# Modulated block: state-space scan, pooling mixer and gated feed-forward, with states

A Trainium2 kernel in Tile, and a series of changes to it. Each change is traced through the code, then its result is given.

The kernel runs one modulated block over 288 token columns: 256 of one sequence and eight short sequences of four. Weights stream from `wflat` through rings of slots handled by `_W`; `split` cuts those of the main projections into an F32R high and low part, and `mm3` accumulates three products per tile in PSUM. `operand` stores activations with even tokens in the first half of a tile and odd tokens in the second, and `turns` restores token order when a matmul streams them. Generators such as `ada_visits`, `conv_group` and `state_units` are advanced between the main matmuls, some by `pull`, so that modulation, convolution, scan and state work overlaps the projections. Dependencies recorded per tile, slot counts per tag and explicit program-order pins order the engines.

## The inputs

The reference program's inputs, by name, type and shape:

~~~text
x_prompt: float32 [1, 256, 2048]
x_sample: float32 [8, 4, 2048]
c_prompt: float32 [1, 2048]
c_sample: float32 [8, 2048]
state_pool: float32 [1, 8, 15, 512]
state_conv: float32 [1, 8, 3, 2560]
state_ssm: float32 [1, 8, 24, 64, 128]
state_ffn: float32 [1, 8, 2, 5504]
norm1: float32 [1, 2048]
norm2: float32 [1, 2048]
w_ada: float32 [1, 2048, 12288]
b_ada: float32 [1, 12288]
w_in: float32 [1, 2048, 4632]
pool_w: float32 [1, 4, 128, 128]
pool_scale: float32 [1, 512]
conv_w: float32 [1, 4, 2560]
conv_b: float32 [1, 2560]
dt_bias: float32 [1, 24]
a_log: float32 [1, 24]
d_skip: float32 [1, 24]
ssd_norm: float32 [1, 1536]
w_out: float32 [1, 2048, 2048]
w_up: float32 [1, 2048, 11008]
ffn_conv_w: float32 [1, 3, 5504]
ffn_conv_b: float32 [1, 5504]
w_down: float32 [1, 5504, 2048]
norm_f: float32 [2048]
~~~

## The kernel

This version passes the check below. Parts that the changes do not touch are left out, as marked.

~~~python
from collections import deque
from contextlib import ExitStack, contextmanager, nullcontext
import numpy as np
import concourse.bacc as _bacc
import concourse.bass as bass
import concourse.tile as _tile
from concourse import mybir
from concourse._compat import with_exitstack
from concourse.bass_utils import run_bass_kernel_spmd as _run
F32 = mybir.dt.float32
F32R = mybir.dt.float32r
AF = mybir.ActivationFunctionType
ALU = mybir.AluOpType
PSUM = bass.MemoryType.PSUM
P = 128
D = 2048
KT = D // P
NP = 256
NB, NL = 8, 4
NS = NB * NL
N = NP + NS
NC9 = 1 + NB
FT = 43
DFF = FT * P
NH = 24
HG = 6
G6 = HG * 64
XT = 20
PERM = [t for g in range(4) for t in (3 * g, 3 * g + 1, 3 * g + 2, 12 + g, 16 + g)]
UEARLY = [3, 2]
ULATE = [1, 0]
ZEARLY = 2
ET = XT + len(UEARLY) + 3 * ZEARLY
EPS = 1e-6
WU = (14, 2, 2, 2, 4)
RAW0, RAW1, RAWA, RAW2 = 8, 4, 4, 4
RAW3 = 4, 5
AH = 17
SPLIT0, SPLIT1, SPLIT2 = 1, 2, 2
YK = 2
AQ = (4, 4, 4, 4, 8, 8)
BLOCKS = [((0, 1), (0, 28)), ((1, 1), (0, 16)), ((1, 3), (16, 28)), ((2, 2), (0, 16)),
          ((4, 4), (0, 28)), ((8, 4), (0, 28)), ((12, 4), (0, 28))]
VIS = ([14], [1, 9], [2, 6, 10], [4], [9, 20], [9, 20], [])
TP = 0.4
TV, TL = 2.0, 2.8
GB = 4
VA = (5.01 / 28, 11.01 / 62, 0.42)
AK, AO = 2, 4
KQ = 4
RB1, RB2, RB3 = 1.0, 1.0, 1.0
TK = 5
GA = 4
XM = (0, 2, 5, 9)
SM0 = 10
YC = [(0, 1, 0), (1, 1, 0), (2, 2, 0), (6, 2, 1), (4, 2, 0), (8, 2, 0), (10, 2, 0), (12, 2, 1), (14, 2, 0)]
HB = [(0, 3), (3, 3), (6, 2)]
KGROUPS = [(0, 1), (1, 1), (2, 2), (4, 4), (8, 4), (12, 4)]
MIXK = list(range(4, KT)) + UEARLY + ULATE
NZ = 12
TW = (5, 3)
FK = 3
DGROUPS = [(0, 15), (15, 14), (29, 14)]
RAWC = 1024
CW = 3 + NP + NB * 7
CV = CW - 3
DTW = 32 + 24
K_ID, K_S4, K_S2, V_N1, V_BADA = 0, 128, 129, 193, 209
NE = 305
V_N2, V_NF, V_CW, V_CB, V_SN, V_PS, V_FW, V_FB, V_D, V_DTB, V_AL = 0, 16, 32, 112, 132, 144, 148, 277, 320, 332, 333
K_TRI, K_BT4, K_BO4, K_SEL, K_MLO, K_MHI, K_BM4, K_RC = 334, 590, 718, 846, 878, 879, 880, 888
NV = 952
def _xbc_chunks(bi):
    (k0, gk), (a, b) = BLOCKS[bi]
    mper = RAWC // (gk * P)
    cuts = [a, *([4, 8] if bi == 0 else []), *range(a + (12 if bi == 0 else mper), b, mper), b]
    return [(list(range(k0, k0 + gk)), list(range(m, n))) for m, n in zip(cuts, cuts[1:])]
def _need_order():
# ... lines 79 to 81 left out
    for bi, ((_, gk), (a, b)) in enumerate(BLOCKS[:-1]):
        chunks = {ms[0]: ci for ci, (_, ms) in enumerate(_xbc_chunks(bi))}
        for i, m in enumerate(range(a, b)):
            if m in chunks and (bi or chunks[m] > 1):
                need.append((t - TL, ("xbc", bi, chunks[m])))
            t += TP * gk
            if i in VIS[bi]:
                gi, q = next(visits)
                need += [(t, ("ada", gi, q + j)) for j in range(AQ[gi])]
                t += TV * AQ[gi] / 4
    assert next(visits, None) is None
    return [key for _, key in sorted(need, key=lambda e: e[0])]
class _Stream:
    def __init__(self):
        self.items = {}
        self.size = 0
        self.order = []
    def add(self, key, cols):
        self.items[key] = (self.size, cols)
        self.order.append(key)
        self.size += P * cols
def _wide(part):
    return (KT - KQ) * P // 4 if part == 4 else D // 4
def _halves(nk):
    return [(0, 8), (8, nk - 8)]
def _stream():
    s = _Stream()
    def tile(key, nk):
        for h, (_, n) in enumerate(_halves(nk)):
            s.add(key + (h,), n * P)
# ... lines 112 to 139 left out
_STREAM = _stream()
@with_exitstack
def kernel_body(ctx: ExitStack, tc, ins, outs):
    nc = tc.nc
    S = _STREAM
    wflat = ins["wflat"]
    kp = ctx.enter_context(tc.tile_pool(name="kp", bufs=1))
    pm = ctx.enter_context(tc.tile_pool(name="pm", bufs=3, space=PSUM))
    px = ctx.enter_context(tc.tile_pool(name="px", bufs=4, space=PSUM))
    pa = ctx.enter_context(tc.tile_pool(name="pa", bufs=1, space=PSUM))
    def shift(pool, nbytes):
        pool.tile([P, nbytes // 4], F32, name="shift")
    def aux(name):
        return px.tile([P, 512], F32, tag="aux", name=name)
    ct = kp.tile([P, KT, NC9], F32, tag="asb", name="ct")
    nc.scalar.dma_start(ct, ins["c"])
    early = kp.tile([P, NE], F32, name="early")
    vec = kp.tile([P, NV], F32, name="vec")
# ... lines 158 to 162 left out
    ones = kp.tile([P, P], F32, name="ones")
    nc.vector.memset(ones, 1.0)
    epst = kp.tile([P, 1], F32, name="epst")
    nc.vector.memset(epst, EPS)
    warm = kp.tile([P, 1], F32, name="warm")
    s4 = kp.tile([P, 1], F32, name="s4")
# ... lines 169 to 171 left out
    scp = kp.tile([P, 1], F32, name="scp")
    ada = kp.tile([P, 6, KT, NC9], F32, name="ada")
    amul = kp.tile([P, 2, KT, NC9], F32, name="amul")
    bada = early[:, V_BADA:V_BADA + 96].rearrange("p (a k) -> p a k", a=6)
    sc_c = kp.tile([P, KT, 32], F32, name="sc_c")
# ... lines 177 to 180 left out
    def in_order(*engines):
        traced = nc.cur_bb.bb.instructions
        n0 = len(traced)
        yield
        prev = {}
        for i in list(traced[n0:]):
            if i.engine in engines:
                if i.engine in prev:
                    tc.add_manual_dep(i, prev[i.engine].name, mybir.DependencyInfo(
                        mybir.DependencyClass.NoSync, mybir.DependencyReason.DATA), reason="in_order")
                prev[i.engine] = i
    wps = aux("warm")
    def warm_pe(n, rhs=None):
        for _ in range(n):
            nc.tensor.matmul(wps[:, :P], ones, ones if rhs is None else rhs, start=True, stop=True)
    def turns(ap):
        return ap.rearrange("p (a n) -> p n a", a=2)
    def pairs(ap):
        return ap.rearrange("p (n a) -> p a n", a=2)
    def halves(ap):
        return ap.rearrange("p (a n) -> p a n", a=2)
    def operand(hi, lo, src, scale=None):
        v, o, r = pairs(src), halves(hi), halves(lo)
        if scale is None:
            nc.scalar.copy(o, v)
            nc.vector.tensor_tensor(r, v, o.bitcast(F32), ALU.subtract)
        else:
            nc.scalar.activation(o, v, AF.Identity, scale=scale)
            nc.vector.scalar_tensor_tensor(out=r, in0=v, scalar=scale, in1=o.bitcast(F32), op0=ALU.mult,
                                           op1=ALU.subtract)
    xhi = [None]
    xlo = [None]
    def new_operand(name):
        xhi[0] = [kp.tile([P, N], F32R, tag="xhi", name=f"{name}h{k}", bufs=KT) for k in range(KT)]
        xlo[0] = [kp.tile([P, N], F32R, tag="xlo", name=f"{name}l{k}", bufs=KT) for k in range(KT)]
    def col_sums(ps, src, rhs, first, last):
        for c, a in enumerate((0, P, N - P)):
            nc.tensor.matmul(ps[:, c:c + 1], src[:, a:a + P], rhs, start=first and c == 0, stop=last,
                             skip_group_check=True)
    def rstd_of(ps, n, name, keep=True, mid=None, later=False, twice=False):
        r3 = kp.tile([P, 3], F32, tag="r3", name="r3" + name)
        nc.scalar.activation(r3, ps[:, 0:3], AF.Sqrt, bias=epst[:, 0:1], scale=1.0 / n)
        nc.vector.reciprocal(r3, r3)
        if mid:
            mid()
        def spread():
            pb = aux("pb" + name)
            for c, a in enumerate((0, P, N - P)):
                n0 = max(a, c * P)
                nc.tensor.matmul(pb[:, n0:a + P], r3[:, c:c + 1].to_broadcast([P, P]), ident[:, n0 - a:],
                                 start=True, stop=True)
            return pb[:, :N]
        pb = spread()
        if not keep:
            return pb, None
        src = spread() if twice else pb
        r = kp.tile([P, N], F32, tag="rstd", name=name)
        if later:
            return pb, lambda: (nc.scalar.copy(r, src), r)[1]
        nc.scalar.copy(r, src)
        return pb, r
    wp = [None]
    def load(key, ring="raw", eng=nc.sync):
        off, cols = S.items[key]
        t = wp[0].tile([P, RAWC], F32, tag=ring, name="raw_" + "_".join(map(str, key)))
        eng.dma_start(t[:, :cols], wflat[off:off + P * cols].rearrange("(p n) -> p n", p=P))
        return t
    queue = deque(_need_order())
    ahead = {}
    nloads = [0]
    def top_up():
        while queue and nloads[0] - min((n for n, _ in ahead.values()), default=nloads[0]) < RAW0 + RAW1 + RAWA:
            key = queue.popleft()
            ahead[key] = (nloads[0], load(key))
            nloads[0] += 1
    def fetch(key):
        return ahead.pop(key)[1]
    def split_steps(raw, a, n, name):
        hi = wp[0].tile([P, RAWC], F32R, tag="whi", name="whi_" + name)
        yield nc.scalar.copy(hi[:, :n], raw[:, a:a + n])
        lo = wp[0].tile([P, RAWC], F32R, tag="wlo", name="wlo_" + name)
        yield hi, lo, nc.vector.tensor_tensor(lo[:, :n], raw[:, a:a + n], hi[:, :n].bitcast(F32), ALU.subtract)
    def split(raw, a, n, name, urgent=True, pin=False):
        with tc.high_priority() if urgent else nullcontext():
            cast, (hi, lo, rest) = split_steps(raw, a, n, name)
        if pin:
            tc.keep_in_program_order(cast)
            tc.keep_in_program_order(rest)
        return hi, lo
    def mm3(ps, whi, wlo, c, bh, bl, first, last, n=P):
        w = slice(c * n, c * n + n)
        bh, bl = turns(bh), turns(bl)
        nc.tensor.matmul(ps, whi[:, w], bh, start=first, stop=False)
        nc.tensor.matmul(ps, whi[:, w], bl, start=False, stop=False)
        nc.tensor.matmul(ps, wlo[:, w], bh, start=False, stop=last)
    def mm3_by_kind(outs_, whi, wlo, bh, bl, first, last):
        with in_order(nc.tensor.engine):
            for w, b, f, e in ((whi, bh, first, False), (wlo, bh, False, False), (whi, bl, False, last)):
                for c, ps in enumerate(outs_):
                    nc.tensor.matmul(ps[:, :N], w[:, c * P:c * P + P], turns(b), start=f, stop=e)
    ready = {}
    def project_units(key, nk, opnd=None, order=None):
        name = "_".join(map(str, key))
        ps = pm.tile([P, 512], F32, tag="mm", name="mm_" + name)
        for h, (k0, n) in enumerate(_halves(nk)):
            hi, lo = ready.pop(key + (h,), None) or split(load(key + (h,)), 0, n * P, f"{name}_{h}")
            for i in range(n):
                k = k0 + i
                ko = order[k] if order else k
                bh, bl = (xhi[0][ko], xlo[0][ko]) if opnd is None else opnd(k)
                mm3(ps[:, :N], hi, lo, i, bh, bl, k == 0, k == nk - 1)
                if k % YK == YK - 1 or k == nk - 1:
                    yield ps
    def project(key, nk, opnd=None, order=None):
        for ps in project_units(key, nk, opnd, order):
            pass
        return ps
    def ada_sb(ps, nb, name, r=P):
        asb = kp.tile([P, 512], F32, tag="asb", name="asb_" + name)
        nc.scalar.copy(asb[0:r, :nb], ps[0:r, :nb])
        return asb
    def ada_tr(asb, nb, name, r=P):
        pt = aux("adat_" + name)
        for i in range(nb // P):
            nc.tensor.transpose(pt[:, i * r:(i + 1) * r], asb[0:r, i * P:(i + 1) * P], ident[0:r, 0:r])
        return pt
    def ada_scale(which, part, norm, k0, gk):
        nc.vector.scalar_tensor_tensor(
            out=amul[:, which, k0:k0 + gk, :], in0=ada[:, part, k0:k0 + gk, :], scalar=1.0,
            in1=norm[:, k0:k0 + gk].unsqueeze(2).to_broadcast([P, gk, NC9]),
            op0=ALU.add, op1=ALU.mult)
    def ada_group_units(gi):
# ... lines 313 to 317 left out
        ps = pa.tile([P, 512], F32, tag="ada", name=f"adag{gi}")
# ... lines 319 to 342 left out
        if gk == 1:
# ... lines 344 to 348 left out
            if gi == 0:
                warm_pe(WU[4], asb[:, 0:P])
                yield
        else:
            pt = ada_tr(ada_sb(ps, nb, f"g{gi}", r), nb, f"g{gi}", r)
        if gi == 0:
            nc.vector.tensor_scalar(amul[:, 0, 0, :], pt[:, 32:32 + NC9], scp, early[:, V_N1:V_N1 + 1],
                                    ALU.add, ALU.mult)
            nc.vector.tensor_scalar(ada[:, 0, 0, :], pt[:, 0:NC9], bada[:, 0, 0:1], None, ALU.add)
            return
        for i in range(nb // P):
            o = ada[:, 0:2, k0:k0 + gk, :].rearrange("p a (b i) c -> p a b i c", b=nj // 2)[:, :, :, i, :]
            b = bada[:, 0:2, k0:k0 + gk].rearrange("p a (b i) -> p a b i", b=nj // 2)[:, :, :, i]
            src = pt[:, i * r:(i + 1) * r].rearrange("p (a b c) -> p a b c", a=2, b=nj // 2)[:, :, :, 0:NC9]
            nc.vector.tensor_tensor(o, src, b.unsqueeze(3).to_broadcast([P, 2, nj // 2, NC9]), ALU.add)
        ada_scale(0, 1, early[:, V_N1:V_N1 + KT], k0, gk)
    def whole(ps, chunks, step, pin, begun=0, w=512):
        n = 0
        for k, h, raw in chunks[::-1]:
            for j in (2 * h, 2 * h + 1):
                with tc.high_priority() if n else nullcontext():
                    i = nc.tensor.matmul(ps[32 * j:32 * j + 32, :w], sc_c[:, k, :],
                                         raw[:, w * (j % 2):w * (j % 2) + w], start=not begun and k == step - 1,
                                         stop=k == KT - step, tile_position=(0, 32 * j))
                if n or pin:
                    tc.keep_in_program_order(i)
                n += 1
    def ada_visits(parts, step, ps=None, begun=0, apart=False, own=None):
        plan = [(part, k0) for part in parts for k0 in range(begun, KT, step)]
        ahead, end, done = [], None, [0]
        def chunks(v):
            part, k0 = plan[v]
            for k in range(k0, k0 + step):
                for h in range(2):
                    eng = nc.sync if own is None or done[0] < own else nc.gpsimd
                    ahead.append((k, h, load(("adap", part, k, h), "rawa", eng)))
                    done[0] += 1
                    if apart:
                        yield
            for _ in range(1 if apart else 3):
                yield
        yield from chunks(0)
        for v, (part, k0) in enumerate(plan):
            if end:
                ada_end(*end)
                end = None
            if k0 == 0:
                ps = pa.tile([P, 512], F32, tag="ada", name=f"adap{part}")
            whole(ps, ahead, step, True, begun, _wide(part))
            ahead.clear()
            if k0 + step == KT:
                end = part, ada_sb(ps, _wide(part), f"p{part}")
            yield
            if v + 1 < len(plan):
                yield from chunks(v + 1)
        ada_end(*end)
        yield
    def ada_end(part, asb):
        w = _wide(part)
        n = w // P
        pt = ada_tr(asb, w, f"p{part}")
        with tc.high_priority():
            nc.vector.tensor_tensor(ada[:, part, 0:4 * n].rearrange("p (j i) c -> p i j c", j=4),
                                    pt[:, :w].rearrange("p (i j c) -> p i j c", i=n, j=4)[:, :, :, 0:NC9],
                                    bada[:, part, 0:4 * n].rearrange("p (j i) -> p i j", j=4).unsqueeze(3)
                                    .to_broadcast([P, n, 4, NC9]), ALU.add)
        if part == 4:
            ada_scale(1, 4, vec[:, V_N2:V_N2 + KT], 0, 4 * n)
    def samp(ap):
        return ap.rearrange("p (b l) -> p b l", b=NB)
    def modulate(*args):
        for _ in modulate_steps(*args):
            pass
    def modulate_steps(xv, rstd, which, shp, k0, gk, name, eng=None, act=False):
        h = kp.tile([P, 4, N], F32, tag="hmod", name="h_" + name, bufs=2)
        hv = h[:, :gk, :]
        nc.vector.tensor_tensor(hv, xv,
                                rstd.unsqueeze(1).to_broadcast([P, gk, N]), ALU.mult)
        yield
        for i in range(gk):
            am, sh = amul[:, which, k0 + i, 0:1], ada[:, shp, k0 + i, 0:1]
            if act:
                nc.scalar.activation(h[:, i, 0:NP], h[:, i, 0:NP], AF.Identity, bias=sh, scale=am)
            else:
                nc.vector.tensor_scalar(h[:, i, 0:NP], h[:, i, 0:NP], am, sh, ALU.mult, ALU.add)
        hs = hv[:, :, NP:N].rearrange("p k (b l) -> p k b l", b=NB)
        sa = amul[:, which, k0:k0 + gk, 1:NC9].unsqueeze(3).to_broadcast([P, gk, NB, NL])
        sb = ada[:, shp, k0:k0 + gk, 1:NC9].unsqueeze(3).to_broadcast([P, gk, NB, NL])
        eng = eng or nc.gpsimd
        eng.tensor_tensor(hs, hs, sa, ALU.mult)
# ... lines 439 to 442 left out
    def modulate_direct(xv, rstd, which, shp, k, name, act=False):
        t = kp.tile([P, 4, N], F32, tag="hmod", name="h_" + name, bufs=2)
# ... lines 445 to 463 left out
    class _W:
        def __init__(self):
            self.slots = {"raw": [], "rawa": [], "whi": [], "wlo": []}
            self.i = dict.fromkeys(self.slots, 0)
        def turn(self, ring):
            sl = self.slots[ring]
            r = self.i[ring] % len(sl) if sl else 0
            self.slots[ring], self.i[ring] = sl[r:] + sl[:r], 0
        def add(self, pool, ring, tag, n):
            self.turn(ring)
            self.slots[ring] += [(pool, tag, n)] * n
        def move(self, tag, a, b):
            self.turn(a)
            self.turn(b)
            self.slots[b] += [x for x in self.slots[a] if x[1] == tag]
            self.slots[a] = [x for x in self.slots[a] if x[1] != tag]
        def drop(self, pool):
            for ring in self.slots:
                self.turn(ring)
                self.slots[ring] = [x for x in self.slots[ring] if x[0] is not pool]
        def tile(self, shape, dt, tag, name):
            pool, tag, n = self.slots[tag][self.ix(tag)]
            return pool.tile(shape, dt, tag=tag, name=name, bufs=n)
        def ix(self, ring):
            self.i[ring] += 1
            return (self.i[ring] - 1) % len(self.slots[ring])
    wp[0] = _W()
    w1 = ctx.enter_context(tc.tile_pool(name="w1", bufs=1, side="right"))
# ... lines 492 to 494 left out
    mx = mx_ctx.enter_context(tc.tile_pool(name="mx", bufs=1))
    xa = []
    for q in range(4):
        t = mx.tile([P, 4, N], F32, tag="blk", name=f"xa{q}", bufs=4)
        nc.sync.dma_start(t, ins["x"][:, 4 * q:4 * q + 4, :])
        xa.append(t)
    def xav(k0, gk):
        return xa[k0 // 4][:, k0 % 4:k0 % 4 + gk, :]
    w0_ctx = ExitStack()
    w0 = w0_ctx.enter_context(tc.tile_pool(name="w0", bufs=1))
# ... lines 505 to 508 left out
    cvp = [mx.tile([P, 5, CW], F32, tag="cvp", name=f"cvp{g}", bufs=4) for g in range(4)]
    def cvs(g):
        return cvp[g][:, :, 3 + NP:].rearrange("p m (b l) -> p m b l", l=7)
    cvts = {}
    def cvt(g):
        if g not in cvts:
            cvts[g] = sx[0].tile([P, 5, NS], F32, tag="cvt", name=f"cvt{g}", bufs=2)
        return cvts[g]
    for g in range(4):
        nc.vector.memset(cvp[g][:, :, 0:3], 0.0)
    upp = mx.tile([P, 4, 15 + N], F32, name="upp")
    ups = mx.tile([P, 4, NB, 19], F32, name="ups")
    nc.vector.memset(upp[:, :, 0:15], 0.0)
    new_operand("h1")
    selr = mx.tile([P, 32], F32R, name="selr")
    csr = mx.tile([P, N], F32R, name="csr")
    def late_loads():
        nc.vector.tensor_copy(selr, seli)
        nc.vector.tensor_scalar(csr, vec[:, K_TRI:K_TRI + N], 0.0, None, ALU.mult)
    def late_states():
        nc.sync.dma_start(poolw, ins["pool_w"])
        n = XT * NB * 3
        st = sx[0].tile([P, n + 4 * NB * 15], F32, name="st")
        nc.sync.dma_start(st, ins["st"])
        stc.append(st[:, 0:n].rearrange("p (g m b l) -> p g m b l", g=4, m=5, b=NB))
        nc.gpsimd.tensor_copy(ups.rearrange("p m b l -> p (m b) l")[:, :, 0:15],
                              st[:, n:].rearrange("p (m l) -> p m l", l=15))
    stc = []
    poolw = mx.tile([P, 4, P], F32, name="poolw")
    dtr = {}
    etb = kp.tile([P, NB, NH], F32, name="etb")
    def dt_stage(ps):
        tmp = kp.tile([NH, 4, N], F32, tag="hmod", name="dttmp", bufs=2)
        e, z, w, xb = (tmp[:, i, :] for i in range(4))
        t = sx[0].tile([NH, 2, 3 * P], F32, tag="cf", name="dtt", bufs=2)
# ... lines 544 to 561 left out
        an = sx[0].tile([NH, 1], F32, name="an")
# ... lines 563 to 573 left out
        tok = sx[0].tile([P, 11 * NH], F32, name="tok")
# ... lines 575 to 587 left out
        csd = sx[0].tile([P, 2, 3, NH], F32, name="csd")
# ... lines 589 to 597 left out
        ex = sx[0].tile([P, 2, NH], F32, name="ex")
# ... lines 599 to 602 left out
        dm = sx[0].tile([P, NB, NH], F32, tag="cm", name="dm")
# ... lines 604 to 616 left out
    def xbc_units(bi):
        (_, gk), _ = BLOCKS[bi]
        end = bi + 1 == len(BLOCKS)
        for ci, (ks, ms) in enumerate(_xbc_chunks(bi)):
# ... lines 621 to 624 left out
            if bi + ci == 0:
                begun = [aux(f"xbc0_{m}") if m % 2 else pm.tile([P, 512], F32, tag="mm", name=f"xbc0_{m}")
                         for m in ms]
                mm3_by_kind(begun, hi, lo, xhi[0][0], xlo[0][0], True, gk == 1)
            for b, m in enumerate(ms):
                if begun:
                    ps = begun[b]
                else:
                    ps = (aux(f"xbc{bi}_{m}") if bi < GB and m % 2 else
                          pm.tile([P, 512], F32, tag="mm", name=f"xbc{bi}_{m}"))
# ... lines 635 to 656 left out
    def drain(gen):
        for _ in gen:
            pass
    cfs = {}
    def conv_group(g):
        cf = sx[0].tile([P, 5, CW], F32, tag="cf", name=f"cf{g}", bufs=2)
# ... lines 663 to 678 left out
        ncv = sx[0].tile([P, 5, 27], F32, tag="ncv", name=f"ncv{g}")
# ... lines 680 to 687 left out
    zy = [mx.tile([P, 3, N], F32, name=f"zy{g}") for g in range(ZEARLY)] + [None] * (4 - ZEARLY)
    zdone = {(g, t) for g in range(ZEARLY) for t in range(3)}
    h0t = {}
    ssq = kp.tile([P, N], F32, tag="ssx", name="ssq")
    sbx = kp.tile([P, P + G6], F32, name="sbx")
    def load_h0(g):
        for i, (b0, nb) in enumerate(HB):
            t = mx.tile([P, 3, G6], F32, tag="blk", name=f"h0_{g}_{i}", bufs=4)
            nc.sync.dma_start(t[:, 0:nb, :], ins["h0"][b0:b0 + nb, :, g, :].rearrange("b p n -> p b n"))
            h0t[g, i] = t
    def h0b(g, b):
        return h0t[g, b // 3][:, b % 3, :]
    def bc64(ap):
        return ap.unsqueeze(2).to_broadcast([ap.shape[0], HG, 64])
    def heads(ap):
        return ap.rearrange("p (h q) -> p h q", h=HG)
    def ssd_group(g):
        cf = cfs[g]
        cff = cf.rearrange("p m n -> p (m n)")
        def toks(r, c):
            return cff[:, r * CW + c * P:r * CW + c * P + P]
        hs = slice(HG * g, HG * g + HG)
        dt = dtr["dt"]
        xdt = kp.tile([P, 3, G6], F32, tag="hmod", name=f"xdt{g}", bufs=2)
        xde = kp.tile([P, 3, G6], F32, tag="hmod", name=f"xde{g}", bufs=2)
# ... lines 713 to 719 left out
        bt = sx[0].tile([P, 3, P], F32, tag="bt", name=f"bt{g}")
# ... lines 721 to 729 left out
        cb = sx[0].tile([P, N], F32, tag="cb", name=f"cb{g}")
# ... lines 731 to 735 left out
        s1 = sx[0].tile([P, G6], F32, tag="s1", name=f"s1_{g}")
# ... lines 737 to 739 left out
        hf = sx[0].tile([P, G6], F32, tag="hf", name=f"hf{g}")
# ... lines 741 to 745 left out
        s2 = sx[0].tile([P, G6], F32, tag="s2", name=f"s2_{g}")
# ... lines 747 to 749 left out
        cm = sx[0].tile([P, NB * 36], F32, tag="cm", name=f"cm{g}")
# ... lines 751 to 759 left out
        yo = sx[0].tile([P, G6], F32, tag="yo", name=f"yo{g}")
# ... lines 761 to 765 left out
        def decays(t):
            e = sx[0].tile([P, 2, N], F32, tag="e", name=f"e{g}_{t}", bufs=2)
            ec = sx[0].tile([P, 2, P], F32, tag="ec", name=f"ec{g}_{t}", bufs=2)
# ... lines 769 to 780 left out
        def outputs(t, e, ec):
# ... lines 782 to 802 left out
            sq = kp.tile([P, N], F32, tag="xsq", name=f"ysq{g}_{t}", bufs=2)
# ... lines 804 to 820 left out
    def zy_of(g):
        if zy[g] is None:
            zy[g] = mx.tile([P, 3, N], F32, tag="cvp", name=f"zy{g}", bufs=4)
        return zy[g]
    pout = []
    def pool_units(g):
# ... lines 827 to 829 left out
        for st in range(g + 1):
            tp = kp.tile([P, 15 + NP], F32, tag="xsq", name=f"pp{g}_{st}", bufs=2)
            ts_ = sx[0].tile([P, NB, 19], F32, tag="pools", name=f"pq{g}_{st}", bufs=2)
# ... lines 833 to 837 left out
        if not pout:
            pout.append(mx.tile([P, 4, N], F32, tag="cvp", name="pout", bufs=4))
# ... lines 840 to 853 left out
    def uz_units(m):
        for ps in project_units(("uz", m), KT, order=MIXK if m == ULATE[-1] else None):
            yield
        if m < 4:
            nc.scalar.copy(upp[:, m, 15:15 + NP], ps[:, 0:NP])
            nc.scalar.copy(ups[:, m, :, 15:19], samp(ps[:, NP:N]))
        else:
            g, t = divmod(m - 4, 3)
            nc.scalar.activation(zy_of(g)[:, t, :], ps[:, :N], AF.Silu)
            zdone.add((g, t))
    def chain(*gens):
        for gn in gens:
            yield from gn
    adas = ada_visits((2, 3), AK)
    with in_order(*(e.engine for e in (nc.tensor, nc.scalar, nc.vector))):
# ... lines 869 to 871 left out
        for q in range(4):
            sq = kp.tile([P, 4, N], F32, tag="hmod", name=f"sq{q}", bufs=2)
# ... lines 874 to 885 left out
        sqs = kp.tile([P, N], F32, tag="xsq", name="sqs", bufs=2)
# ... lines 887 to 908 left out
    def next_groups():
        for gi in range(1, len(KGROUPS)):
            k0, gk = KGROUPS[gi]
            yield from ada_group_units(gi)
            drain(mod if gi == 1 else modulate_steps(xav(k0, gk), rstd1, 0, 0, k0, gk, f"g{gi}", None, True))
            yield
    nxt = next_groups()
    conv0 = conv_group(0)
    def zip2(a, b):
        a, b = iter(a), iter(b)
        live = 2
        while live:
            live = 0
            for gn in (a, b):
                try:
                    next(gn)
                    live += 1
                    yield
                except StopIteration:
                    pass
    def h0s(g):
        load_h0(g)
        yield from ()
    def take(gn, n):
        for _ in range(n):
            next(gn)
            yield
# ... lines 936 to 939 left out
    credit = {}
    def pull(gn, rate):
        credit[id(gn)] = credit.get(id(gn), 0.0) + rate
        while credit[id(gn)] >= 1:
            credit[id(gn)] -= 1
            next(gn, None)
    nloads[0] = len(first) + KT // 4
    for bi in range(len(BLOCKS)):
        last = bi + 1 == len(BLOCKS)
        top_up()
        if last:
            wp[0].drop(w0)
            wp[0].move("rawa", "raw", "rawa")
            w0_ctx.close()
            sx[0] = mx_ctx.enter_context(tc.tile_pool(name="sx", bufs=1, reuse_waits="tile"))
            wp[0].add(sx[0], "raw", "raw", 1)
            raw = load(("dt",))[:, :KT * NH].rearrange("p (k h) -> p k h", h=NH)
            wdt = wp[0].tile([P, RAWC], F32R, tag="whi", name="whi_dt")
            with tc.high_priority():
                nc.gpsimd.memset(wdt.bitcast(F32), 0.0)
                both = wdt[:, :DTW * KT].rearrange("p (k c) -> p k c", c=DTW)
                nc.scalar.copy(both[:, :, 0:NH], raw)
                nc.vector.tensor_tensor(both[:, :, 32:32 + NH], raw, both[:, :, 0:NH].bitcast(F32), ALU.subtract)
            ps = pm.tile([P, 512], F32, tag="mm", name="mm_dt")
            for k in range(KT):
                w = wdt[:, DTW * k:DTW * k + P]
                nc.tensor.matmul(ps[:, :N], w, turns(xhi[0][k]), start=k == 0, stop=False)
                nc.tensor.matmul(ps[:, :N], w, turns(xlo[0][k]), start=False, stop=k == KT - 1)
            late_states()
            next(adas)
            dt_stage(ps)
        elif bi == 4:
# ... lines 972 to 974 left out
        for i, m in enumerate(xbc_units(bi)):
            if not last:
                top_up()
                if bi == 0 and i in (3, 7, 13):
                    ci = {3: 2, 7: 3, 13: 4}[i]
                    ready["xbc", 0, ci] = split(fetch(("xbc", 0, ci)), 0, len(_xbc_chunks(0)[ci][1]) * P,
# ... lines 981 to 984 left out
            else:
                pull(back, 0.5 if m < 20 else RB1) if m >= 9 else None
                pull(adas, 4 * VA[0])
    late = {}
    n = 0
    zlast = 3 * (4 - ZEARLY) * KT // YK
    for m in list(range(4 + 3 * ZEARLY, 16)) + ULATE:
        for _ in uz_units(m):
            n += 1
            for gn in late.values():
                pull(gn, 0.5)
            pull(adas, 4 * VA[1])
            pull(back, RB2 if n <= zlast else RB3)
            if n == zlast:
                drain(back)
                back = ssd3
        if m < 4:
            late[m] = pool_units(m)
            next(late[m])
    drain(adas)
    wp[0].move("rawa", "rawa", "raw")
    adas = ada_visits((4,), AO, apart=True, own=RAWA + RAW2 + RAW3[1])
    for h, (_, n) in enumerate(_halves(KT)):
        ready[("out", 0, h)] = split(load(("out", 0, h)), 0, n * P, f"out_0_{h}")
    drain(back)
    npl = kp.tile([P, 4, 135], F32, tag="hmod", name="npl", bufs=2)
    nc.gpsimd.tensor_copy(npl[:, :, 0:15], upp[:, :, NP:15 + NP])
    nc.gpsimd.tensor_copy(npl[:, :, 15:135].rearrange("p g (b l) -> p g b l", b=NB), ups[:, :, :, 4:19])
    nc.gpsimd.dma_start(outs["o_pool"], npl)
    new_operand("mix")
    def mix_pool(g):
        operand(xhi[0][g], xlo[0][g], pout[0][:, g, :])
    for g in range(4):
        for t in range(3):
            k = 4 + 3 * g + t
            gv = vec[:, V_SN + 3 * g + t:V_SN + 3 * g + t + 1]
            operand(xhi[0][k], xlo[0][k], zy[g][:, t, :], gv)
    def out_units(m):
        pz = pm.tile([P, 512], F32, tag="mm", name=f"mm_out_{m}")
        pp = aux(f"mm_outp_{m}")
        for h, (k0, n) in enumerate(_halves(KT)):
            hi, lo = ready.pop(("out", m, h), None) or split(load(("out", m, h)), 0, n * P, f"out_{m}_{h}")
            for i in range(n):
                k = k0 + i
                mm3((pz if k < NZ else pp)[:, :N], hi, lo, i, xhi[0][MIXK[k]], xlo[0][MIXK[k]],
                    k in (0, NZ), k in (NZ - 1, KT - 1))
                if k % YK == YK - 1:
                    yield pz, pp
    out0 = out_units(0)
    for i in range(KT // YK):
# ... lines 1035 to 1039 left out
                mix_pool(g)
        if i == 3:
            psq = aux("ysum")
            col_sums(psq, ssq, ones[:, 0:1], True, True)
            _, rstdy = rstd_of(psq, NH * 64, "rstdy")
    wp[0].drop(sx[0])
    mx_ctx.close()
    ff = ctx.enter_context(tc.tile_pool(name="ff", bufs=1, reuse_waits="tile"))
    w2 = ctx.enter_context(tc.tile_pool(name="w2", bufs=1, reuse_waits="tile", side="right"))
    w3_ctx = ExitStack()
    w3 = w3_ctx.enter_context(tc.tile_pool(name="w3", bufs=1, reuse_waits="tile"))
    x = ff.tile([P, KT, N], F32, name="x")
    NG = 2 + NP + NB * 6
    rt = [kp.tile([P, N], F32, tag="ssx", name="rt2")]
    def residual(ps, part, m):
        nc.vector.scalar_tensor_tensor(out=x[:, m, 0:NP], in0=ps[:, 0:NP], scalar=ada[:, part, m, 0:1],
                                       in1=x[:, m, 0:NP], op0=ALU.mult, op1=ALU.add)
        t = kp.tile([P, NB, NL], F32, tag="rsd", name=f"rs{part}_{m}", bufs=2)
        nc.vector.tensor_tensor(t, samp(ps[:, NP:N]),
                                ada[:, part, m, 1:NC9].unsqueeze(2).to_broadcast([P, NB, NL]), ALU.mult)
        xs = samp(x[:, m, NP:N])
        (nc.vector if m == KT - 1 else nc.gpsimd).tensor_tensor(xs, xs, t, ALU.add)
    def out_norm(pz, m):
        t = ff.tile([P, NG], F32, tag="gc", name=f"oz{m}", bufs=2)[:, :N]
        nc.vector.tensor_tensor(t, pz[:, :N], rstdy, ALU.mult)
        residual(t, 2, m)
    def squares(m, name):
        sq = kp.tile([P, N], F32, tag="xsq", name=f"sq{name}_{m}", bufs=2)
        for c in [slice(0, NP), slice(NP, N)] if m == KT - 1 else [slice(0, N)]:
            nc.scalar.activation(sq[:, c], x[:, m, c], AF.Square)
        if m == 0:
            nc.gpsimd.tensor_copy(rt[0], sq)
        elif m < KT - 1:
            nc.gpsimd.tensor_tensor(rt[0], rt[0], sq, ALU.add)
        else:
            sq_last[0] = sq
        if m == KT - 3:
            nc.scalar.activation(warm, sq[:, 0:1], AF.Sqrt)
    sq_last = [None]
    def final_sum(name, rname, keep=True):
        ps = fsum.pop()
        col_sums(ps, sq_last[0], ones[:, 0:1], False, True)
        return rstd_of(ps, D, rname, keep)
    fsum = []
    def all_but_last(name):
        ps = aux(name)
        fsum.append(ps)
        col_sums(ps, rt[0], ones[:, 0:1], True, False)
    for m in range(16):
        if m in XM:
            sl = slice(4 * XM.index(m), 4 * XM.index(m) + 4)
            nc.sync.dma_start(x[:, sl, :], ins["x"][:, sl, :])
        if m == 1:
            wp[0].move("rawa", "raw", "rawa")
            for ring, tag, n in (("rawa", "raw", RAW2), ("whi", "whi", SPLIT2), ("wlo", "wlo", SPLIT2)):
                wp[0].add(w2, ring, tag, n)
            wp[0].add(w3, "raw", "raw", RAW3[0])
            wp[0].add(w3, "rawa", "rawa", RAW3[1])
        if m == 0:
            out_norm(ps0[0], m)
        else:
            for i, (pz, pp) in enumerate(out_units(m)):
                if m == KT - 1 and i == 5:
                    all_but_last("ssum2")
                if i == NZ // YK - 1:
                    out_norm(pz, m)
                pull(adas, VA[2])
        residual(ps0[1] if m == 0 else pp, 2, m)
        squares(m, "a")
        if m == 14:
            drain(adas)
    for k in range(2):
        ready[("upk", k)] = split(load(("upk", k)), 0, 2 * FK * P, f"upk{k}")
    fill = [load(("adaq", q), "rawa") for q in range(KT // 2)]
    psl = pa.tile([P, 512], F32, tag="ada", name="adaq")
    def fill_in(n):
        for k in range(KT // GA * n, KT // GA * (n + 1)):
            for j in range(4):
                c = 512 * (k % 2) + P * j
                nc.tensor.matmul(psl[32 * j:32 * j + 32, :P], sc_c[:, k, :], fill[k // 2][:, c:c + P],
                                 start=k == 0, stop=k == KT - 1, tile_position=(0, 32 * j))
    def fill_end(asb):
        pt = ada_tr(asb, P, "q")
        nc.vector.tensor_tensor(ada[:, 4, KT - KQ:], pt[:, :P].rearrange("p (j c) -> p j c", j=4)[:, :, 0:NC9],
                                bada[:, 4, KT - KQ:].unsqueeze(2).to_broadcast([P, KQ, NC9]), ALU.add)
        ada_scale(1, 4, vec[:, V_N2:V_N2 + KT], KT - KQ, KQ)
    new_operand("h2")
    def upk(k):
        return split(load(("upk", k)), 0, 2 * FK * P, f"upk{k}", urgent=k > 3)
# ... lines 1129 to 1144 left out
    up0 = [(pm.tile([P, 512], F32, tag="mm", name=f"mm_up{i}") if i < 3 else aux(f"mm_up{i}"))
# ... lines 1146 to 1157 left out
    fa = ctx.enter_context(tc.tile_pool(name="fa", bufs=1, reuse_waits="tile"))
    stf = ff.tile([P, FT, NB, 2], F32, name="stf")
    nc.gpsimd.dma_start(stf, ins["st_ffn"])
    nff = ff.tile([P, FT, 18], F32, name="nff")
    acts = {}
    def up_pair(j):
# ... lines 1164 to 1167 left out
        gb = ff.tile([P, NG], F32, tag="gb", name=f"gb{j}", bufs=2)
# ... lines 1169 to 1176 left out
        gc = ff.tile([P, NG], F32, tag="gc", name=f"gc{j}", bufs=2)
# ... lines 1178 to 1185 left out
        act = ff.tile([P, N], F32, tag="act", name=f"act{j}", bufs=2)
# ... lines 1187 to 1189 left out
        ah = fa.tile([P, N], F32R, tag="ah", name=f"ah{j}", bufs=AH)
        al = fa.tile([P, N], F32R, tag="al", name=f"al{j}", bufs=AH)
        operand(ah, al, act)
        acts[j] = (ah, al)
    def state_units():
        def load_states(g, b):
            t = kp.tile([P, 2, G6], F32, tag="hmod", name=f"hst{g}_{b}", bufs=2)
            nc.sync.dma_start(t, ins["h0"][b:b + 2, :, g, :].rearrange("b p n -> p b n"))
            return t
        for g in range(4):
            sq = kp.tile([P, P + G6], F32, tag="hmod", name=f"sq{g}", bufs=2)
            for r in range(4):
                nc.gpsimd.dma_start(sq[NS * r:NS * r + NS, :], sbx[NS * g:NS * g + NS, :])
            yield
            sp = kp.tile([P, P + G6], F32R, tag="hmod", name=f"sp{g}", bufs=2)
            nc.scalar.copy(sp, sq)
            bq = kp.tile([P, P], F32, tag="ssx", name=f"bq{g}")
            nc.vector.scalar_tensor_tensor(out=bq, in0=sp[:, 0:P].bitcast(F32), scalar=vec[:, K_MLO:K_MLO + 1],
                                           in1=sq[:, 0:P], op0=ALU.mult, op1=ALU.add)
            xm = kp.tile([P, G6], F32R, tag="asb", name=f"xm{g}")
            nc.vector.scalar_tensor_tensor(out=xm, in0=sp[:, P:].bitcast(F32), scalar=vec[:, K_MHI:K_MHI + 1],
                                           in1=sq[:, P:], op0=ALU.mult, op1=ALU.add)
            for b in range(0, NB, 2):
                hv = load_states(g, b)
                bm = kp.tile([P, 2, P], F32R, tag="xsq", name=f"bm{g}_{b}", bufs=2)
                nc.vector.tensor_tensor(bm, bq.unsqueeze(1).to_broadcast([P, 2, P]),
                                        vec[:, K_BM4 + b:K_BM4 + b + 2].unsqueeze(2).to_broadcast([P, 2, P]),
                                        ALU.mult)
                yield
                for i in range(2):
                    hh = hv[:, i, :].rearrange("p (h q) -> p h q", h=HG)
                    nc.gpsimd.tensor_tensor(hh, hh, bc64(etb[:, b + i, HG * g:HG * g + HG]), ALU.mult)
                    ph = aux(f"hs{g}_{b + i}")
                    nc.tensor.matmul(ph[:, :G6], bm[:, i, :], xm, start=True, stop=True)
                    nc.vector.tensor_tensor(hv[:, i, :], hv[:, i, :], ph[:, :G6], ALU.add)
                nc.gpsimd.dma_start(outs["o_ssms"][b:b + 2, :, g, :].rearrange("b p n -> p b n"), hv)
                yield
    states = state_units()
    def down(gi):
        k0, nk = DGROUPS[gi]
        last = gi == len(DGROUPS) - 1
        for m in range(16):
            for i, ps in enumerate(project_units(("down", gi, m), nk, lambda k: acts[k0 + k])):
                if last and m == KT - 1 and i == 5:
                    all_but_last("ssumf")
            residual(ps, 5, m)
            if last:
                squares(m, "f")
                nc.scalar.activation(x[:, m, :], x[:, m, :], AF.Identity, scale=vec[:, V_NF + m:V_NF + m + 1])
    for gi, (k0, nk) in enumerate(DGROUPS):
        for j in range(k0, k0 + nk):
# ... lines 1241 to 1253 left out
    rt[0] = kp.tile([P, N], F32, tag="ssx", name="rtf")
    down(len(DGROUPS) - 1)
    tl = pm.tile([P, 512], F32, tag="mm", name="tail")
    def tail_pe(n):
        for _ in range(n):
            nc.tensor.matmul(tl[:, :P], ones, ones, start=True, stop=True)
# ... lines 1260 to 1271 left out
def _ftile(a):
    t = a.shape[0] // P
    return np.ascontiguousarray(np.moveaxis(a.reshape((t, P) + a.shape[1:]), 0, 1))
def _layout(inp):
# ... lines 1276 to 1281 left out
    def put(o, a, to=vec):
        a = _ftile(a)
        a = a.reshape(P, -1)
        to[:, o:o + a.shape[1]] = a
# ... lines 1286 to 1298 left out
    k[:, K_TRI:K_TRI + 2 * P] = np.tile(i[:, None] <= i[None, :], (1, 2))
    l32, m32 = np.arange(32)[:, None], np.arange(32)[None, :]
    same = l32 // NL == m32 // NL
    k[:32, K_BT4:K_BT4 + P] = np.tile(same & (l32 <= m32), (1, 4))
    k[:32, K_BO4:K_BO4 + P] = np.tile(same, (1, 4))
    k[:, K_SEL:K_SEL + 32] = np.tile(np.eye(32), (4, 1))
# ... lines 1305 to 1310 left out
    early[:, K_S2:K_S2 + 64] = np.tile(np.eye(64), (2, 1))
# ... lines 1312 to 1319 left out
    def tiles(mat):
        return mat.reshape(mat.shape[0] // P, P, mat.shape[1] // P, P)
# ... lines 1322 to 1362 left out
_OUTS = {
# ... lines 1364 to 1370 left out
def _feat(a):
    a = np.moveaxis(a, 0, 1)
    return a.reshape((a.shape[0] * P,) + a.shape[2:])
def kernel(**inputs):
    ins = _layout(inputs)
    nc = _bacc.Bacc("TRN2", target_bir_lowering=False, num_devices=1, dynamic_dma_scratch_size=8192)
    i = {n: nc.dram_tensor(n, a.shape, F32, kind="ExternalInput").ap() for n, a in ins.items()}
    o = {n: nc.dram_tensor(n, s, F32, kind="ExternalOutput").ap() for n, s in _OUTS.items()}
# ... lines 1379 to 1388 left out
    def prm(a, n):
        return np.ascontiguousarray(a[:, 0:n].T)[None, None]
    def smp(a, n):
        return np.ascontiguousarray(a[:, n:].reshape(-1, NB, n).transpose(1, 2, 0))[None]
# ... lines 1393 to 1397 left out
~~~

## The check

Each version is built for the chip and then run in the instruction-level simulator with its race detector on. The run must end, and the outputs must be finite and agree with the reference within bounds. A version can fail by a data race (a PSUM bank conflict among them), a semaphore race, a deadlock, NaN or inf, wrong values, a read of memory that it has not written, or a refusal by the build. The simulator fills memory that was never written with NaN and refuses most reads of bytes that still belong to an earlier tile. Tile gives a tile its slot at its first write; tiles of one tag take their slots in the order in which the code first writes them, while other ready work may be reordered; a deadlock over slots is found when the kernel is built.

## Change 1, to the kernel above

~~~diff
--- before.py
+++ after.py
@@ -65,6 +65,7 @@
 CW = 3 + NP + NB * 7
 CV = CW - 3
 DTW = 32 + 24
+XH = 208
 K_ID, K_S4, K_S2, V_N1, V_BADA = 0, 128, 129, 193, 209
 NE = 305
 V_N2, V_NF, V_CW, V_CB, V_SN, V_PS, V_FW, V_FB, V_D, V_DTB, V_AL = 0, 16, 32, 112, 132, 144, 148, 277, 320, 332, 333
@@ -1206,9 +1207,10 @@
             bq = kp.tile([P, P], F32, tag="ssx", name=f"bq{g}")
             nc.vector.scalar_tensor_tensor(out=bq, in0=sp[:, 0:P].bitcast(F32), scalar=vec[:, K_MLO:K_MLO + 1],
                                            in1=sq[:, 0:P], op0=ALU.mult, op1=ALU.add)
-            xm = kp.tile([P, G6], F32R, tag="asb", name=f"xm{g}")
-            nc.vector.scalar_tensor_tensor(out=xm, in0=sp[:, P:].bitcast(F32), scalar=vec[:, K_MHI:K_MHI + 1],
-                                           in1=sq[:, P:], op0=ALU.mult, op1=ALU.add)
+            xm = kp.tile([P, 2, XH], F32R, tag="asb", name=f"xm{g}")[:, :, 0:G6 // 2]
+            nc.vector.scalar_tensor_tensor(out=xm, in0=pairs(sp[:, P:].bitcast(F32)),
+                                           scalar=vec[:, K_MHI:K_MHI + 1],
+                                           in1=pairs(sq[:, P:]), op0=ALU.mult, op1=ALU.add)
             for b in range(0, NB, 2):
                 hv = load_states(g, b)
                 bm = kp.tile([P, 2, P], F32R, tag="xsq", name=f"bm{g}_{b}", bufs=2)
@@ -1220,7 +1222,7 @@
                     hh = hv[:, i, :].rearrange("p (h q) -> p h q", h=HG)
                     nc.gpsimd.tensor_tensor(hh, hh, bc64(etb[:, b + i, HG * g:HG * g + HG]), ALU.mult)
                     ph = aux(f"hs{g}_{b + i}")
-                    nc.tensor.matmul(ph[:, :G6], bm[:, i, :], xm, start=True, stop=True)
+                    nc.tensor.matmul(ph[:, :G6], bm[:, i, :], xm.rearrange("p a n -> p n a"), start=True, stop=True)
                     nc.vector.tensor_tensor(hv[:, i, :], hv[:, i, :], ph[:, :G6], ALU.add)
                 nc.gpsimd.dma_start(outs["o_ssms"][b:b + 2, :, g, :].rearrange("b p n -> p b n"), hv)
                 yield
~~~

The change stores `xm` as two padded halves of `XH` columns in the `"asb"` slot, filled through `pairs`, and lets the state matmul read it through a rearranged view. Two things are to be checked: whether the order in which the matmul streams `xm` matches the columns of `hv` that `ph` is added to, and whether the padded tile fits its slot with every column read having been written.

`pairs` is `p (n a) -> p a n` with `a=2`, so `xm[:, a, n]` receives source column 2n + a, for n from 0 to 191. The matmul streams `xm.rearrange("p a n -> p n a")`, in which `a` runs fastest, so streamed column c = 2n + a is source column c again. `ph[:, :G6]` therefore holds columns 0 to 383 in source order. `load_states` moves `n` unpermuted, so `hv[:, i, :]` has that order too. The Trainium skill, page "TensorE: Matmul & The Clock Gate", allows 512 moving columns; 384 fit.

The tile has 2 × 208 columns of four bytes, 1664 bytes per partition. Tag `"asb"` shares one slot sized to its largest tile, and the `[P, 512]` tile of `ada_sb` makes that at least 2048 bytes. The vector instruction writes columns 0–191 and 208–399. The pad, 192–207 and 400–415, lies outside the view `[:, :, 0:G6 // 2]`, so the matmul never reads it. For g > 0 the slot's preceding `xm` is last read by the eight state matmuls of group g − 1, which stand earlier in `state_units`, so its release comes.

Verdict: it passes the check.

Result: the version passed the check.

## Change 2, to the kernel above

~~~diff
--- before.py
+++ after.py
@@ -963,8 +963,8 @@
             ps = pm.tile([P, 512], F32, tag="mm", name="mm_dt")
             for k in range(KT):
                 w = wdt[:, DTW * k:DTW * k + P]
-                nc.tensor.matmul(ps[:, :N], w, turns(xhi[0][k]), start=k == 0, stop=False)
-                nc.tensor.matmul(ps[:, :N], w, turns(xlo[0][k]), start=False, stop=k == KT - 1)
+                nc.tensor.matmul(ps[:, :N], w, xhi[0][k], start=k == 0, stop=False)
+                nc.tensor.matmul(ps[:, :N], w, xlo[0][k], start=False, stop=k == KT - 1)
             late_states()
             next(adas)
             dt_stage(ps)
@@ -1013,7 +1013,8 @@
     nc.gpsimd.dma_start(outs["o_pool"], npl)
     new_operand("mix")
     def mix_pool(g):
-        operand(xhi[0][g], xlo[0][g], pout[0][:, g, :])
+        nc.scalar.copy(xhi[0][g], pout[0][:, g, :])
+        nc.vector.tensor_tensor(xlo[0][g], pout[0][:, g, :], xhi[0][g].bitcast(F32), ALU.subtract)
     for g in range(4):
         for t in range(3):
             k = 4 + 3 * g + t
~~~

The change drops `turns` from the moving operands of the `mm_dt` matmuls and makes `mix_pool` write its `xhi` and `xlo` tiles directly instead of through `operand`. Two things are to be checked: whether the columns of `mm_dt` reach `dt_stage` in the token order it expects, and whether the tiles `mix_pool` writes have the column layout that `mm3` reads in `out_units`.

`turns` views 288 stored columns as `p (a n) -> p n a`, so streamed column j is stored column (j % 2) · 144 + j // 2. `mm3` reads the h1 tiles that way, and `uz_units` copies its `ps[:, 0:NP]` straight into `upp` as tokens 0 to 255. Stored column 1 is thus token 2, and stored column 144 is token 1. The `mm_dt` matmuls now stream stored order: column 1 carries token 2, column 144 carries token 1. `dt_stage(ps)` is unchanged and still takes column j for token j, so step sizes land on the wrong tokens, and `ssd_group` works from `dtr["dt"]`.

`mix_pool` now writes token c to stored column c, while `mm3` in `out_units` still applies `turns`. `MIXK[12:16]` is 3, 2, 1, 0, the pool tiles, and these accumulate in `pp`; its column 1 receives pool token 144. `pz` is built from `operand` tiles, so its column 1 is token 1. `residual` adds both into the same columns of `x`.

The `mm_dt` fault comes first, in the last pass over `BLOCKS`. Nothing stops either; the outputs stay finite, and those that follow from the step sizes or from `x` are wrong.

Verdict: it gives wrong values.

Result: the version gave wrong values.

~~~text
output 0 (1, 256, 2048): relative error 7.410e-01 (under 2e-2 is asked for); farthest at (0, 118, 755): 64.39010620117188 for -135.82997131347656
output 1 (8, 4, 2048): relative error 7.114e-01 (under 2e-2 is asked for); farthest at (0, 3, 395): -40.823707580566406 for 111.35665893554688
output 2 (1, 1, 15, 512): relative error 2.830e-06 (under 2e-2 is asked for); farthest at (0, 0, 2, 210): 4.030761241912842 for 4.030788421630859
output 3 (1, 1, 3, 2560): relative error 1.826e-06 (under 2e-2 is asked for); farthest at (0, 0, 2, 1053): 4.167794704437256 for 4.167807579040527
output 4 (1, 1, 24, 64, 128): relative error 1.297e+00 (under 2e-2 is asked for); farthest at (0, 0, 7, 0, 75): 5.733669281005859 for 0.8277002573013306
[cut]
~~~

## Change 3, on top of change 1

~~~diff
--- before.py
+++ after.py
@@ -240,6 +240,11 @@
             return pb, lambda: (nc.scalar.copy(r, src), r)[1]
         nc.scalar.copy(r, src)
         return pb, r
+    def rstd_wide(ps, n, name):
+        r = kp.tile([P, N], F32, tag="rstd", name=name)
+        nc.scalar.activation(r, ps[:, :N], AF.Sqrt, bias=epst[:, 0:1], scale=1.0 / n)
+        nc.vector.reciprocal(r, r)
+        return r
     wp = [None]
     def load(key, ring="raw", eng=nc.sync):
         off, cols = S.items[key]
@@ -1041,8 +1046,8 @@
                 mix_pool(g)
         if i == 3:
             psq = aux("ysum")
-            col_sums(psq, ssq, ones[:, 0:1], True, True)
-            _, rstdy = rstd_of(psq, NH * 64, "rstdy")
+            nc.tensor.matmul(psq[:, :N], ones, ssq, start=True, stop=True)
+            rstdy = rstd_wide(psq, NH * 64, "rstdy")
     wp[0].drop(sx[0])
     mx_ctx.close()
     ff = ctx.enter_context(tc.tile_pool(name="ff", bufs=1, reuse_waits="tile"))
@@ -1104,7 +1109,8 @@
                     all_but_last("ssum2")
                 if i == NZ // YK - 1:
                     out_norm(pz, m)
-                pull(adas, VA[2])
+                if m > 1:
+                    pull(adas, VA[2])
         residual(ps0[1] if m == 0 else pp, 2, m)
         squares(m, "a")
         if m == 14:
~~~

The change computes `rstdy` from one all-ones matmul over `ssq` with `rstd_wide`, and stops pulling `adas` during `m == 1`. Two things are to be checked: whether `rstdy` holds each token's full scale on every partition, in the column order `out_norm` uses, and whether the `adas` loads and matmuls, issued later, still find their slots and complete `ada[:, 4]` before its readers.

In the version it starts from, `spread` put the scale of `ssq` column n at column n, the column `out_norm` multiplies. The new matmul computes `ones.T @ ssq`, so each of 128 rows of `psq[:, :N]` holds the full partition sum of column n. Its 288 floats take 1152 bytes of one 2 KiB bank, in a single group with `start=True, stop=True`. `rstd_wide` forms sqrt(sum/1536 + `EPS`) and its reciprocal, so `rstdy` is right on every partition and in `out_norm`'s order.

`adas` takes 41 steps: four visits of 8 loads, one trailing yield and one yield after `whole`, then one for `ada_end`. At 0.42 a pull that needs 98 pulls. With 8 per `m` from `m == 2`, the last falls in `m == 14`, where `drain(adas)` finishes anything left. `fill_end` and the `h2` operands follow the loop.

The ring gains 4 slots from `w2` and 5 from `w3` at `m == 1`, before the first pull. `whole` consumes all 8 chunks before `adas` issues another load, so at least nine slots face at most eight unread tiles.

Verdict: it passes the check.

Result: the version passed the check.

## Change 4, to the kernel above

~~~diff
--- before.py
+++ after.py
@@ -367,8 +367,8 @@
         for k, h, raw in chunks[::-1]:
             for j in (2 * h, 2 * h + 1):
                 with tc.high_priority() if n else nullcontext():
-                    i = nc.tensor.matmul(ps[32 * j:32 * j + 32, :w], sc_c[:, k, :],
-                                         raw[:, w * (j % 2):w * (j % 2) + w], start=not begun and k == step - 1,
+                    i = nc.tensor.matmul(ps[32 * j:32 * j + 32, :], sc_c[:, k, :],
+                                         raw[:, 512 * (j % 2):512 * (j % 2) + 512], start=not begun and k == step - 1,
                                          stop=k == KT - step, tile_position=(0, 32 * j))
                 if n or pin:
                     tc.keep_in_program_order(i)
@@ -394,26 +394,24 @@
                 end = None
             if k0 == 0:
                 ps = pa.tile([P, 512], F32, tag="ada", name=f"adap{part}")
-            whole(ps, ahead, step, True, begun, _wide(part))
+            whole(ps, ahead, step, True, begun)
             ahead.clear()
             if k0 + step == KT:
-                end = part, ada_sb(ps, _wide(part), f"p{part}")
+                end = part, ada_sb(ps, 512, f"p{part}")
             yield
             if v + 1 < len(plan):
                 yield from chunks(v + 1)
         ada_end(*end)
         yield
     def ada_end(part, asb):
-        w = _wide(part)
-        n = w // P
-        pt = ada_tr(asb, w, f"p{part}")
+        pt = ada_tr(asb, 512, f"p{part}")
         with tc.high_priority():
-            nc.vector.tensor_tensor(ada[:, part, 0:4 * n].rearrange("p (j i) c -> p i j c", j=4),
-                                    pt[:, :w].rearrange("p (i j c) -> p i j c", i=n, j=4)[:, :, :, 0:NC9],
-                                    bada[:, part, 0:4 * n].rearrange("p (j i) -> p i j", j=4).unsqueeze(3)
-                                    .to_broadcast([P, n, 4, NC9]), ALU.add)
+            nc.vector.tensor_tensor(ada[:, part].rearrange("p (j i) c -> p i j c", j=4),
+                                    pt.rearrange("p (i j c) -> p i j c", i=4, j=4)[:, :, :, 0:NC9],
+                                    bada[:, part].rearrange("p (j i) -> p i j", j=4).unsqueeze(3)
+                                    .to_broadcast([P, 4, 4, NC9]), ALU.add)
         if part == 4:
-            ada_scale(1, 4, vec[:, V_N2:V_N2 + KT], 0, 4 * n)
+            ada_scale(1, 4, vec[:, V_N2:V_N2 + KT], 0, KT)
     def samp(ap):
         return ap.rearrange("p (b l) -> p b l", b=NB)
     def modulate(*args):
~~~

The change makes `whole`, `ada_visits` and `ada_end` use a fixed width of 512 for every part, where `_wide(part)` was used before. Two things are to be checked: whether every column of `raw` that `whole` reads for part 4 was written by its `load`, at the offset now used, and whether `ada_end` and `fill_end` together leave the right values in `ada[:, 4]` and `amul[:, 1]`.

`_wide(4)` is (16 − 4) · 128 // 4 = 384, so the unchanged `whole` reads columns 0–767 of a part 4 chunk. Each k has `D` = 2048 columns; `fill_in` takes 512 of them from the `"adaq"` tiles, leaving 1536, or 768 for each of two chunks. `load` fills only `t[:, :cols]` of a 1024-column tile, so columns 768–1023 stay unwritten.

The first part 4 visit loads k = 0 to 3, and `whole` walks `chunks[::-1]`, so it begins with k = 3, h = 1. Its j = 2 matmul reads columns 0–511, all written. Its j = 3 matmul reads 512–1023, and the last 256 were never written for this tile. Slots in `w2` and `w3` were opened after `mx_ctx.close()` released the `sx` scratch, so such bytes either still belong to an earlier tile, and the read is refused, or hold the NaN of memory never written.

`ada_end` holds a second fault, reached only after every part 4 `whole`: block 6h + c // 128 now lands at index 8h + c // 128. Blocks 6–9 would sit at 8–11, and `fill_end` replaces only 12–15.

Verdict: it reads memory that it has not written, or goes out of bounds.

Result: the version read memory that it had not written, or went out of bounds.

~~~text
RuntimeError: Attempt to read data for sbuf tensor raw_adap_4_3_1_4929 (id: 647) accessed memory that's potentially conflicting with
  - yo3_4183 (line 758, id: 520)
  - e3_1_4296 (line 765, id: 539)
~~~
